# A change to a kernel

A Trainium2 kernel in Tile for eight cores. Each change is traced through the code before it is run; then its result is given, and at the end why.

## The reference

~~~python
import jax, jax.numpy as jnp
from jax import lax
import numpy as np
D_MODEL = 1024
BATCH = 1
SEQ = 512
DEPTH = 1
N_META = 16
CHUNK = 128
PAD = CHUNK - N_META
RET_HEADS = 4
RET_DK = D_MODEL // RET_HEADS
RET_DV = 2 * RET_DK
SB_HEADS = D_MODEL // 64
SB_DH = 64
D_FF = -(-8 * D_MODEL // (3 * 256)) * 256
ROPE_BASE = 10000.0
NORM_EPS = 1e-6
GN_EPS = 1e-5
PROJ_SPLIT = (
    RET_HEADS * RET_DK,
    RET_HEADS * RET_DK,
    RET_HEADS * RET_DV,
    RET_HEADS * RET_DV,
    SB_HEADS * SB_DH,
    SB_HEADS * SB_DH,
    SB_HEADS * SB_DH,
    D_MODEL,
    D_MODEL,
)
PROJ_WIDTH = sum(PROJ_SPLIT)
kernel_name = "hybrid_retention_stickbreaking_block"
def rmsnorm(x, g):
    xf = x.astype(jnp.float32)
    y = xf * lax.rsqrt(jnp.mean(xf * xf, axis=-1, keepdims=True) + NORM_EPS)
    return (y * g.astype(jnp.float32)).astype(x.dtype)
def rotary(x, pos):
    half = x.shape[-1] // 2
    inv = ROPE_BASE ** (-jnp.arange(half, dtype=jnp.float32) / half)
    ang = pos[:, None] * inv[None, :]
    cos, sin = jnp.cos(ang), jnp.sin(ang)
    x1, x2 = x[..., :half], x[..., half:]
    return jnp.concatenate([x1 * cos - x2 * sin, x1 * sin + x2 * cos], axis=-1)
def retention_chunkwise(q, k, v):
    B, H, Lp, dk = q.shape
    dv = v.shape[-1]
    n = Lp // CHUNK
    log_g = jnp.log1p(-(2.0 ** (-5.0 - jnp.arange(H, dtype=jnp.float32))))
    idx = jnp.arange(CHUNK, dtype=jnp.float32)
    diff = idx[:, None] - idx[None, :]
    decay = jnp.where(diff >= 0, jnp.exp(log_g[:, None, None] * jnp.maximum(diff, 0.0)), 0.0)
    zeta = jnp.exp(log_g[:, None] * (CHUNK - 1.0 - idx))[:, :, None]
    xi = jnp.exp(log_g[:, None] * (idx + 1.0))[:, :, None]
    g_chunk = jnp.exp(log_g * CHUNK)[:, None, None]
    qc = q.reshape(B, H, n, CHUNK, dk)
    kc = k.reshape(B, H, n, CHUNK, dk)
    vc = v.reshape(B, H, n, CHUNK, dv)
    scores = jnp.einsum('bhncd,bhnsd->bhncs', qc, kc) * decay[:, None]
    inner = jnp.einsum('bhncs,bhnse->bhnce', scores, vc)
    def step(state, inp):
        q_i, k_i, v_i = inp
        cross = jnp.einsum('bhcd,bhde->bhce', q_i, state) * xi
        state = g_chunk * state + jnp.einsum('bhsd,bhse->bhde', k_i, v_i * zeta)
        return state, cross
    s0 = jnp.zeros((B, H, dk, dv), jnp.float32)
    _, cross = lax.scan(step, s0, (qc.transpose(2, 0, 1, 3, 4), kc.transpose(2, 0, 1, 3, 4), vc.transpose(2, 0, 1, 3, 4)))
    out = inner + cross.transpose(1, 2, 0, 3, 4)
    return out.reshape(B, H, Lp, dv)
def head_groupnorm(y):
    mu = jnp.mean(y, axis=-1, keepdims=True)
    var = jnp.mean(jnp.square(y - mu), axis=-1, keepdims=True)
    return (y - mu) * lax.rsqrt(var + GN_EPS)
def stick_breaking(q, k, v):
    Lp, d = q.shape[2], q.shape[3]
    scale = d ** -0.5
    outs = []
    for i in range(Lp // CHUNK):
        lk = (i + 1) * CHUNK
        q_blk = q[:, :, i * CHUNK:lk]
        k_pre, v_pre = k[:, :, :lk], v[:, :, :lk]
        z = jnp.einsum('bhtd,bhsd->bhts', q_blk, k_pre) * scale
        t_pos = i * CHUNK + jnp.arange(CHUNK)
        s_pos = jnp.arange(lk)
        valid = (s_pos[None, :] < t_pos[:, None]) & (s_pos[None, :] >= PAD)
        log_not = jnp.where(valid, jax.nn.log_sigmoid(-z), 0.0)
        after = lax.cumsum(log_not, axis=3, reverse=True) - log_not
        a = jnp.where(valid, jnp.exp(jax.nn.log_sigmoid(z) + after), 0.0)
        outs.append(jnp.einsum('bhts,bhse->bhte', a, v_pre))
    return jnp.concatenate(outs, axis=2)
def hybrid_mixer(hn, w_in, w_ret_out, w_sb_out, w_out):
    B, L, _ = hn.shape
    dtype = hn.dtype
    proj = hn @ w_in
    rq, rk, rv, rg, sq, sk, sv, ga, gb = jnp.split(proj, list(np.cumsum(PROJ_SPLIT)[:-1]), axis=-1)
    def heads(t, h):
        t = t.reshape(B, L, h, -1).transpose(0, 2, 1, 3).astype(jnp.float32)
        return jnp.pad(t, ((0, 0), (0, 0), (PAD, 0), (0, 0)))
    def merge_heads(t):
        t = t[:, :, PAD:]
        return t.transpose(0, 2, 1, 3).reshape(B, L, -1)
    pos = jnp.arange(L + PAD, dtype=jnp.float32) - PAD
    q_r = rotary(heads(rq, RET_HEADS), pos) * (RET_DK ** -0.5)
    k_r = rotary(heads(rk, RET_HEADS), pos)
    y_ret = head_groupnorm(retention_chunkwise(q_r, k_r, heads(rv, RET_HEADS)))
    y_ret = (jax.nn.silu(rg.astype(jnp.float32)) * merge_heads(y_ret)).astype(dtype) @ w_ret_out
    y_sb = merge_heads(stick_breaking(heads(sq, SB_HEADS), heads(sk, SB_HEADS), heads(sv, SB_HEADS)))
    y_sb = y_sb.astype(dtype) @ w_sb_out
    merged = jax.nn.sigmoid(ga) * y_ret + jax.nn.sigmoid(gb) * y_sb
    return merged @ w_out
def swiglu(hn, w_ffn_in, w_ffn_out):
    a, b = jnp.split(hn @ w_ffn_in, 2, axis=-1)
    return (jax.nn.silu(a) * b) @ w_ffn_out
def setup_float32(seed: int = 0) -> dict:
    key = jax.random.key(0)
    ks = jax.random.split(key, 12)
    f32 = jnp.float32
    nrm = lambda k, shape, fan: jax.random.normal(k, shape, f32) * (fan ** -0.5)
    gain = lambda k: 1.0 + 0.02 * jax.random.normal(k, (DEPTH, D_MODEL), f32)
    return {
        "x": jax.random.normal(ks[0], (BATCH, SEQ, D_MODEL), f32),
        "meta_tokens": jax.random.normal(ks[1], (N_META, D_MODEL), f32),
        "w_in": nrm(ks[2], (DEPTH, D_MODEL, PROJ_WIDTH), D_MODEL),
        "w_ret_out": nrm(ks[3], (DEPTH, RET_HEADS * RET_DV, D_MODEL), RET_HEADS * RET_DV),
        "w_sb_out": nrm(ks[4], (DEPTH, SB_HEADS * SB_DH, D_MODEL), SB_HEADS * SB_DH),
        "w_out": nrm(ks[5], (DEPTH, D_MODEL, D_MODEL), D_MODEL),
        "w_ffn_in": nrm(ks[6], (DEPTH, D_MODEL, 2 * D_FF), D_MODEL),
        "w_ffn_out": nrm(ks[7], (DEPTH, D_FF, D_MODEL), D_FF),
        "norm_mix_pre": gain(ks[8]),
        "norm_mix_post": gain(ks[9]),
        "norm_ffn_pre": gain(ks[10]),
        "norm_ffn_post": gain(ks[11]),
    }
def reference_float32(x, meta_tokens, w_in, w_ret_out, w_sb_out, w_out, w_ffn_in, w_ffn_out,
              norm_mix_pre, norm_mix_post, norm_ffn_pre, norm_ffn_post):
    B = x.shape[0]
    meta = jnp.broadcast_to(meta_tokens.astype(x.dtype)[None], (B, N_META, x.shape[-1]))
    h = jnp.concatenate([meta, x], axis=1)
    for l in range(DEPTH):
        mix = hybrid_mixer(rmsnorm(h, norm_mix_pre[l]), w_in[l], w_ret_out[l], w_sb_out[l], w_out[l])
        h = h + rmsnorm(mix, norm_mix_post[l])
        ff = swiglu(rmsnorm(h, norm_ffn_pre[l]), w_ffn_in[l], w_ffn_out[l])
        h = h + rmsnorm(ff, norm_ffn_post[l])
    return h[:, N_META:]
_drawn_inputs = setup_float32
def setup_float32(seed=0):
    import zlib
    import numpy as np
    out = dict(_drawn_inputs(seed))
    spreads = {}
    factors = {'norm_mix_post': 3.466, 'norm_ffn_pre': 3.518, 'norm_ffn_post': 4.904}
    for name, (base, spread) in spreads.items():
        noise = np.random.default_rng([zlib.crc32(name.encode()), seed]).standard_normal(out[name].shape)
        drawn = base * np.exp(spread * noise) if base else spread * noise
        out[name] = __import__('jax').numpy.asarray(drawn.astype(out[name].dtype))
    for name, factor in factors.items():
        out[name] = (out[name] * factor).astype(out[name].dtype)
    return out
def setup_inputs():
    return {k: jnp.asarray(v).astype(jnp.bfloat16) for k, v in setup_float32(0).items()}
def reference(**inputs):
    out = reference_float32(**{k: v.astype(jnp.float32) for k, v in inputs.items()})
    return jax.tree.map(lambda v: v.astype(jnp.bfloat16), out)
~~~

## The kernel

This version passes the check below. Parts that the changes do not touch are left out, as marked.

~~~python
import numpy as np
import ml_dtypes
from concourse import mybir, bass
from concourse.libnrt import PhysicalAddress, get_dma_mask_from_physical, logical_to_physical_core_id
AF = mybir.ActivationFunctionType
ALU = mybir.AluOpType
BF = mybir.dt.bfloat16
F32 = mybir.dt.float32
ALL = [list(range(8))]
FAR = 1.0e30
def input_shard_spec():
    return {}
def _tables():
    bf = ml_dtypes.bfloat16
    half = 128
    inv = 10000.0 ** (-np.arange(half, dtype=np.float64) / half)
    pos = np.concatenate([np.arange(512) + 16, np.arange(16)]).astype(np.float64)
    ang = inv[:, None] * pos[None, :]
    rot = np.concatenate([np.cos(ang), np.sin(ang)], axis=1)
    decay = np.zeros((4, 128, 1024))
    s = np.arange(128)[:, None].astype(np.float64)
    t = np.arange(512)[None, :].astype(np.float64)
# ... lines 23 to 35 left out
def kernel(tc, ins, outs):
# ... lines 37 to 46 left out
    with contextlib.ExitStack() as es:
# ... lines 48 to 50 left out
        tags = {"scr": "kq", "xown": "xm", "th": "w_sq", "sqv": "w_sk", "sg": "w_sv", "kraw": "td", "sbr": "ysT", "gt": "td",
                "h2T": "wz", "s32": "xm", "xs": "t0", "xbuf": "t0", "h2allB": "t4", "w_qk": "t4", "w_fo1": "w_ro", "w_fo2": "w_so", "scr2": "hnT", "w_f": "spaT", "rallA": "t6", "rallB": "t7",
                "r1": "t6", "r2": "t7", "actA": "r3", "krc": "tb", "qrc": "tb", "krs": "tc", "qrs": "tc", "ysnd": "rot",
                "trawA": "skT", "trawB": "grawA", "accA": "tc", "accB": "qr", "rbA": "tb", "rbB": "tb"}
        def T(shape, dt, name):
            return pool.tile(shape, dt, name=name, tag=tags.get(name, name))
        def P(shape=(128, 512), dt=F32):
            return ps.tile(list(shape), dt, name="bank", tag="bank")
        load = nc.sync.dma_start
        def after(ld, other):
            tc.add_manual_dep(ld.ins, other.ins.name, mybir.DependencyInfo(mybir.DependencyClass.Sync, mybir.DependencyReason.DATA), reason="load after exchange")
# ... lines 62 to 67 left out
        gcol = T([16, 128], BF, "gcol")
        nc.scalar.dma_start(out=gcol[0:8, :], in_=ins["norm_mix_pre"][0, :].rearrange("(k p) -> k p", p=128))
        nc.scalar.dma_start(out=gcol[8:16, :], in_=ins["norm_ffn_pre"][0, :].rearrange("(k p) -> k p", p=128))
        xm = T([16, 1024], BF, "xm")
        ident, tri, nones, mask = (mats[:, i, :] for i in range(4))
# ... lines 73 to 75 left out
        def wload(name, col0, n, mult):
            t = T([128, 8, n], BF, name)
            load(out=t[:], in_=w_in[0, :, bass.ds(mult * n + col0, n)].rearrange("(k p) c -> p k c", p=128))
            return t
# ... lines 80 to 91 left out
        dec = T([128, 2, 512], BF, "dec")
        nc.gpsimd.memset(dec[:, 1, :], 0.0)
        load(out=dec[:, 0, :], in_=decay_d[bass.ds(head, 1), :, 0:512].rearrange("o p t -> p (o t)"))
        load(out=dec[:16, 1, :], in_=decay_d[bass.ds(head, 1), 0:16, 512:1024].rearrange("o p t -> p (o t)"))
        w_rg = wload("w_rg", 4096, 256, pid)
        w_g = T([128, 8, 256], BF, "w_g")
        load(out=w_g[:], in_=w_in[0, :, bass.ds(pid % 2 * 1024 + pid // 2 * 256 + 9216, 256)].rearrange("(k p) c -> p k c", p=128))
        xo = T([128, 2, 256], BF, "xo")
        gmf = T([128, 2, 256], BF, "gmf")
# ... lines 101 to 105 left out
        for i, g in enumerate(("norm_mix_post", "norm_ffn_post")):
            load(out=grow[4 * i:4 * i + 4, :], in_=ins[g][0, :].rearrange("(q c) -> q c", q=4))
        wz = T([128, 512], BF, "wz")
        nc.vector.memset(wz[:], 0.0)
        def warm(n):
            b = P()
            for i in range(n):
                nc.tensor.matmul(b[:], lhsT=wz[:, 0:128], rhs=wz[:], start=i == 0, stop=i == n - 1)
        mflat = mats[:].rearrange("p a b -> p (a b)")
        nc.gpsimd.memset(nones, -1.0)
        nc.gpsimd.memset(mflat[:, 512:704], 0.0)
        nc.gpsimd.memset(mflat[:, 576:592], -1.0)
        nc.gpsimd.memset(mflat[:, 672:688], -1.0)
        for i in (0, 32):
            nc.gpsimd.tensor_copy(mats[i:i + 16, 4, i:i + 16], mats[i:i + 16, 1, i:i + 16])
        quadm = T([128, 128], F32, "quadm")
        quad1 = T([128, 32], F32, "quad1")
# ... lines 123 to 126 left out
        nhalf = T([128, 8], F32, "nhalf")
        nc.gpsimd.memset(nhalf[:], -0.5)
        hnT = T([128, 8, 528], BF, "hnT")
        junk = T([128, 1024], BF, "junk")
        junk2 = T([128, 1024], BF, "junk2")
        gpf = T([128, 16], F32, "gpf")
        tiny = T([128, 1], F32, "tiny")
        nc.gpsimd.memset(tiny[:], 0.0)
        nc.scalar.activation(tiny[:], tiny[:], AF.Softplus)
        ssq = T([128, 5], F32, "ssq")
        nc.gpsimd.memset(ssq[:], 1.0)
        pts = [P((128, 2, 512), BF) for _ in range(4)]
        def square(eng, src, p, c):
            if eng == "a":
                nc.scalar.activation(junk[:p], src, AF.Square, accum_out=ssq[:p, c:c + 1])
            else:
                nc.vector.scalar_tensor_tensor(junk2[:p], src, 1.0, src, op0=ALU.mult, op1=ALU.mult, accum_out=ssq[:p, c:c + 1])
        ptg = P((128, 16), BF)
        gpre, gffn = gpf[:, 0:8], gpf[:, 8:16]
# ... lines 146 to 153 left out
        for k in korder:
            if k in (0, 1, 4):
                nc.scalar.activation(hnT[:, k, 0:512], pts[k // 2][:, k % 2, :], AF.Copy, scale=gpf[:, k:k + 1])
            else:
                nc.vector.tensor_scalar(hnT[:, k, 0:512], pts[k // 2][:, k % 2, :], gpf[:, k:k + 1], None, op0=ALU.mult)
# ... lines 159 to 164 left out
        def rest_of_norms():
            ptm = P((128, 8, 16), BF)
            for k in range(8):
                nc.tensor.transpose(ptm[:, k, :], xm[:, 128 * k:128 * k + 128], ident[:16, :16])
            nc.vector.tensor_tensor(hnT[:, :, 512:528], ptm[:], gpre.unsqueeze(2).to_broadcast([128, 8, 16]), op=ALU.mult)
            square("d", xs[:, 3, :], 128, 3)
            nc.vector.tensor_scalar(ms5[:], ssq[:], 1.0 / 1024, 1e-6, op0=ALU.mult, op1=ALU.add)
            nc.gpsimd.tensor_tensor(rs5[:], ms5[:], nhalf[:, 0:5], op=ALU.pow)
        def projT(w, lo, with_meta=False, ks=range(8)):
            b = P()
            for k in ks:
                nc.tensor.matmul(b[:], lhsT=w[:, k, lo:lo + 128], rhs=hnT[:, k, 0:512], start=k == ks[0], stop=k == ks[-1])
            m = None
            if with_meta:
                m = P((128, 16))
                for k in range(8):
                    nc.tensor.matmul(m[:], lhsT=w[:, k, lo:lo + 128], rhs=hnT[:, k, 512:528], start=k == 0, stop=k == 7)
            return b, m
        def vproj(w, n):
            b = P((128, 512 // n, n))
            for c in range(4):
                for k in range(8):
                    nc.tensor.matmul(b[:, c, :], lhsT=hnT[:, k, 128 * c:128 * c + 128], rhs=w[:, k, :], start=k == 0, stop=k == 7)
            return b
        def meta_T(w, lo, m):
            for k in range(8):
                nc.tensor.matmul(m, lhsT=w[:, k, lo:lo + 128], rhs=hnT[:, k, 512:528], start=k == 0, stop=k == 7)
        def halfproj(w, a, es=(0, 1), b=None, ks=range(8)):
            b = P((128, 2, 256)) if b is None else b
            for e in es:
                for k in ks:
                    nc.tensor.matmul(b[:, e, :], lhsT=w[:, k, 128 * e:128 * e + 128], rhs=hnT[:, k, 256 * a:256 * a + 256], start=k == 0, stop=k == 7)
            return b
        sent = {}
        def exchange(cc, n, dst, src, **pattern):
            sent[n] = cc, cc.remote_dma_broadcast_einops(dst, src, remote_sem=cc.sems[int(n[1:])], **pattern), dst
            return cc.last_trigger
        def receive(*ns):
            for n in ns:
                cc, i, dst = sent[n]
                cc.wait_inc(cc.sems[int(n[1:])], i, acquire=[dst])
        A2A = dict(rearrange="R p e S f -> S p R e f")
        own2 = lambda t: t.rearrange("p e (s f) -> p e s f", s=8)
        ysall = T([128, 8, 2, 32], BF, "ysall")
        sall = [T([128, 8, 32], F32, "sall" + n) for n in "AB"]
        uall = [T([128, 8, 2, 32], BF, "uall" + n) for n in "AB"]
        tall = [T([128, 8, 2, 32], BF, "tall" + n) for n in "AB"]
        kq = T([128, 2, 1056], BF, "kq")
        rvs, rvx, rvt = (T([128, 5], F32, n) for n in ("rvs", "rvx", "rvt"))
        cm1 = tc.collective(replica_groups=ALL, shared_outs=[t[:] for t in [ysall, uall[0], tall[0], sall[0], rvx]] + [kq[:, 1, :]], sems=6)
        cc1 = cm1.__enter__()
        bq, _ = projT(w_sq, 0, ks=korder)
        rest_of_norms()
        rsb = T([128, 512], F32, "rsb")
        bk, m = projT(w_sk, 0, True)
        bv = vproj(w_sv, 128)
        mv = P((128, 16))
        meta_T(w_sv, 0, mv[:])
        rhl = T([128, 2, 5], BF, "rhl")
        nc.vector.tensor_copy(rhl[:, 0, :], rs5[:])
        nc.vector.tensor_tensor(rhl[:, 1, :], rs5[:], rhl[:, 0, :], op=ALU.subtract)
        nc.vector.tensor_tensor(rsq[:], rs5[:], rs5[:], op=ALU.mult)
        br = P()
        brm = P((128, 16))
        for c in range(4):
            for i in range(2):
                nc.tensor.matmul(br[:, 128 * c:128 * c + 128], lhsT=rhl[:, i, c:c + 1].to_broadcast([128, 128]), rhs=ident, start=i == 0, stop=i == 1)
        for i in range(2):
            nc.tensor.matmul(brm[:], lhsT=rhl[:16, i, 4:5].to_broadcast([16, 128]), rhs=ident[:16, :16], start=i == 0, stop=i == 1)
        nc.scalar.activation(rsb[:], br[:], AF.Copy)
        rsbm = T([128, 16], F32, "rsbm")
        nc.scalar.activation(rsbm[:], brm[:], AF.Copy)
        sqT = T([128, 512], BF, "sqT")
        nc.vector.scalar_tensor_tensor(sqT[:], bq[:], 0.125, rsb[:], op0=ALU.mult, op1=ALU.mult)
# ... lines 239 to 241 left out
        svm = T([128, 64], BF, "svm")
        nc.gpsimd.memset(skm[:], 0.0)
        nc.gpsimd.memset(svm[:], 0.0)
        for t, b in ((skm, m), (svm, mv)):
            for h in range(2):
# ... lines 247 to 251 left out
        for i in range(2):
            b, m = projT(w_qk, 128 * i, True)
            nc.scalar.activation(kraw[:, i, 0:512], b[:], AF.Copy)
            nc.vector.tensor_copy(kraw[:, i, 512:528], m[:])
        svt = P((64, 128), BF)
        nc.tensor.transpose(svt[:], svm[:], ident)
        nc.scalar.activation(sv[:64, 0, :], svt[:], AF.Copy)
        tcos = T([128, 2, 528], BF, "krc")
        tsin = T([128, 2, 528], BF, "krs")
        own = kq[:, 0, :].rearrange("p (a t) -> p a t", a=2)
        kr = T([128, 2, 640], BF, "kr")
        qr = T([128, 2, 512], BF, "qr")
        nc.gpsimd.memset(kr[:, :, 528:640], 0.0)
        nc.vector.tensor_tensor(tcos[:], kraw[:], rot[:, 0:1, :].to_broadcast([128, 2, 528]), op=ALU.mult)
        nc.vector.tensor_tensor(tsin[:], kraw[:], rot[:, 1:2, :].to_broadcast([128, 2, 528]), op=ALU.mult)
        nc.vector.tensor_tensor(own[:, 0, :], tcos[:, 0, :], tsin[:, 1, :], op=ALU.subtract)
        rotated = nc.vector.tensor_tensor(own[:, 1, :], tcos[:, 1, :], tsin[:, 0, :], op=ALU.add)
        def phys(arm, r):
            return logical_to_physical_core_id(arm.logical - arm.logical % 8 + r, arm.node_id_4, trn_type="TRN2")
        def send(cc, n, arm, r, src, dst):
            pd = phys(arm, r)
            mask = get_dma_mask_from_physical(arm.pa.phys, pd)
            pa = PhysicalAddress.from_phys(pd)
            cc.remote_dma_fused([bass.RemoteDMATransfer(dma_engine_mask=mask, src=bass.Src(src), dst=bass.Dst(dst, rid=pa.rid, pnc=pa.pnc, write_sem=cc.sems[n].sem))])
        def lanes(arm, r, to):
            return bin(get_dma_mask_from_physical(phys(arm, r), phys(arm, to))).count("1")
        for arm in tc.SwitchCoreId([mybir.EngineType.Pool]):
            me = arm.logical % 8
            send(cc1, 1, arm, me ^ 1, kq[:, 0, :], kq[:, 1, :])
            cc1.wait_inc(cc1.sems[1], lanes(arm, me ^ 1, me), acquire=[kq[:, 1, :]])
        w_ro = T([128, 16, 1024], BF, "w_ro")
        w_so = T([128, 8, 1024], BF, "w_so")
        w_o = T([128, 8, 1024], BF, "w_o")
        w_fo = [T([128, 8, 1024], BF, "w_fo0")]
        wf = ins["w_ffn_out"][0].rearrange("(r q) c -> q r c", q=352)
        def rows(t, src, k0, n=4):
            return load(out=t[:, k0:k0 + n, :], in_=src[0, 128 * k0:128 * (k0 + n), :].rearrange("(k p) c -> p k c", p=128))
        vpid = nc.vector.partition_id()
        def kq_select():
            nc.vector.tensor_copy(kr[:, :, 0:528], kq[:, bass.ds(vpid % 2, 1), :].rearrange("p o (a t) -> p (o a) t", a=2))
            nc.vector.tensor_copy(qr[:], kq[:, bass.ds((vpid + 1) % 2, 1), :].rearrange("p o (a t) -> p (o a) t", a=2)[:, :, 0:512])
        def q0(j):
            return max(j - 1, 0) * 128
        def nrow(j):
            return 16 if j == 0 else 128
# ... lines 297 to 301 left out
        def view(t, h, j, lo, hi):
            i, c = where[h, j]
            return t[:, i, c + lo - q0(j):c + hi - q0(j)]
        def zmm(group, tiles, final):
            todo = [(t, e) for t, i in zip(tiles, group) for e in banks[i]]
            todo.sort(key=lambda te: te[1][2])
            for t, (h, j, lo) in todo:
                n = 512 - q0(j)
                k0 = 128 * (j - 1)
                nc.tensor.matmul(t[:, lo:lo + n], lhsT=skT[64 * h:64 * h + 64, k0:k0 + 128], rhs=sqT[64 * h:64 * h + 64, q0(j):512], start=lo == 0, stop=False)
            for t, (h, j, lo) in todo:
                nc.tensor.matmul(t[:, lo:lo + 128], lhsT=ident, rhs=mask, start=False, stop=final and (lo > 0 or j != 2))
        def soft(group):
            tiles = [P() for _ in group]
            zmm(group, tiles, True)
            for t, i in zip(tiles, group):
                nc.scalar.activation(sp[:, i, 0:wide[i]], t[:, 0:wide[i]], AF.Softplus)
        def zmeta(stop):
            t = P()
            nc.tensor.matmul(t[:64, :], lhsT=skm[:], rhs=sqT[:], start=True, stop=stop)
            return t
# ... lines 323 to 335 left out
        def attn(group):
            tiles = [P() for _ in group]
            zmm(group, tiles, False)
            for t, i in zip(tiles, group):
                for h, j, lo in banks[i]:
                    n = 512 - q0(j)
                    nc.tensor.matmul(t[:, lo:lo + n], lhsT=tri, rhs=sp[:, i, lo:lo + n], start=False, stop=j == 4)
                    if j < 4:
                        src, t0 = {1: (r2, 128), 2: (r3, 256), 3: (None, 384)}[j]
                        rhs = view(sp, h, 4, 384, 512) if src is None else src[:, h, t0:512]
                        nc.tensor.matmul(t[:, lo + t0 - q0(j):lo + n], lhsT=nones, rhs=rhs, start=False, stop=j != 2)
                nc.scalar.activation(aT[:, i, 0:wide[i]], t[:, 0:wide[i]], AF.Exp)
        def attn_meta():
            t = zmeta(False)
            nc.tensor.matmul(t[:64, :], lhsT=trim, rhs=sp[:64, 6, :], start=False, stop=False)
            for h in range(2):
                nc.tensor.matmul(t[:64, :], lhsT=nonem[h], rhs=r1[:, h, :], start=False, stop=h == 1)
            nc.scalar.activation(aT[:64, 6, :], t[:64, :], AF.Exp)
        marks = {}
        mso, rso, rsh, r2n, sso2, csum = (T([128, 2], F32, n) for n in ("mso", "rso", "rsh", "r2n", "sso2", "csum"))
        def own_norm():
            for a in range(2):
                nc.vector.scalar_tensor_tensor(junk2[:, 0:256], xo[:, a, :], 1.0, xo[:, a, :], op0=ALU.mult, op1=ALU.mult, accum_out=sso2[:, a:a + 1])
            bo = P((128, 2))
            nc.tensor.matmul(bo[:], lhsT=quadm[:], rhs=sso2[:], start=True, stop=True)
            nc.vector.tensor_scalar(csum[:], bo[:], 1024e-6, None, op0=ALU.add)
            nc.vector.tensor_scalar(mso[:], csum[:], 1.0 / 1024, None, op0=ALU.mult)
            nc.gpsimd.tensor_tensor(rso[:], mso[:], nhalf[:, 0:2], op=ALU.pow)
            nc.vector.tensor_scalar(rsh[:], rso[:], 0.5, None, op0=ALU.mult)
            nc.vector.scalar_tensor_tensor(r2n[:], rso[:], -1.0 / 512, rso[:], op0=ALU.mult, op1=ALU.mult)
        epsq = T([128, 1], F32, "epsq")
        nc.gpsimd.memset(epsq[:], 4096e-6)
        def own_rows():
            bgain = P((128, 2, 256))
            for a in range(2):
                nc.tensor.matmul(bgain[:, a, :], lhsT=qsel[a], rhs=grow[:], start=True, stop=True)
            nc.scalar.activation(gmf[:], bgain[:], AF.Copy, scale=32.0)
        rv = T([128, 5, 256], BF, "rv")
        nc.gpsimd.memset(rv[:, 0, :], 0.0)
        rvm = T([128, 2, 16], BF, "rvm")
        def rv_meta():
            m = P((128, 2, 16))
            for e in range(2):
                meta_T(w_rv, 128 * e, m[:, e, :])
            nc.scalar.activation(rvm[:], m[:], AF.Copy)
        def rv_meta_T():
            t = P((16, 256), BF)
            for e in range(2):
                nc.tensor.transpose(t[:, 128 * e:128 * e + 128], rvm[:, e, :], ident)
            nc.gpsimd.memset(rvs[:], 0.0)
            nc.scalar.activation(rv[:16, 0, :], t[:], AF.Copy, accum_out=rvs[:16, 0:1])
        def rv_mm(b, c, ks=range(8)):
            for k in ks:
                nc.tensor.matmul(b[:, c % 2, :], lhsT=hnT[:, k, 128 * c:128 * c + 128], rhs=w_rv[:, k, :], start=k == 0, stop=k == 7)
        def rv_copy(a, b):
            for i in range(2):
                c = 1 + 2 * a + i
                nc.scalar.activation(rv[:, c, :], b[:, i, :], AF.Copy, accum_out=rvs[:, c:c + 1])
        def rv_sums():
            for arm in tc.SwitchCoreId([mybir.EngineType.Pool]):
                me = arm.logical % 8
                send(cc1, 5, arm, me ^ 1, rvs[:], rvx[:])
                cc1.wait_inc(cc1.sems[5], lanes(arm, me ^ 1, me), acquire=[rvx[:]])
        def rv_center():
            nc.vector.tensor_tensor(rvt[:], rvs[:], rvx[:], op=ALU.add)
            nc.vector.tensor_scalar(rvt[:], rvt[:], -1.0 / 512, None, op0=ALU.mult)
            for c in range(5):
                n = 128 if c else 16
                nc.vector.tensor_scalar(rv[:n, c, :], rv[:n, c, :], rvt[:n, c:c + 1], None, op0=ALU.add)
        graw = [T([128, 2, 256], BF, "graw" + n) for n in "AB"]
        th = T([128, 2, 2, 256], BF, "th")
        sg = T([128, 2, 2, 256], BF, "sg")
        rsh_b = lambda a: rsb[:, 256 * a:256 * a + 256].unsqueeze(1).to_broadcast([128, 2, 256])
        def gate_raw(a, b, e=slice(0, 2)):
            bc = rsh_b(a)[:, e] if isinstance(e, slice) else rsb[:, 256 * a:256 * a + 256]
            marks['g', a] = nc.vector.tensor_tensor(graw[a][:, e], b[:, e], bc, op=ALU.mult)
            nc.scalar.activation(th[:, a, e], graw[a][:, e], AF.Tanh, scale=0.5)
        def gate_silu(a, e=slice(0, 2)):
            nc.vector.scalar_tensor_tensor(sg[:, a, e], th[:, a, e], 1.0, graw[a][:, e], op0=ALU.add, op1=ALU.mult)
        traw = [T([128, 2, 256], BF, "traw" + n) for n in "AB"]
        gt = T([128, 2, 256], F32, "gt")
        def merge_gate(a, b):
            nc.vector.tensor_tensor(gt[:], b[:], rsh_b(a), op=ALU.mult)
            marks["t", a] = nc.scalar.activation(traw[a][:], gt[:], AF.Tanh, scale=0.5)
            return exchange(*((cc2, "b7") if a else (cc1, "a2")), tall[a][:], own2(traw[a][:]), **A2A)
        sc = T([128, 5, 512], BF, "sc")
        parts = {0: [[(0, 0, 256), (1, 0, 256)], [(2, 128, 256)]],
                 1: [[(0, 256, 512), (1, 256, 512)], [(2, 256, 512), (3, 256, 512)], [(4, 384, 512)]]}
        ysnd = T([128, 2, 2, 256], BF, "ysnd")
        def scores_mm(a):
            for part in parts[a]:
                bank = P()
                lo = 0
                for j, t0, t1 in part:
                    k0 = 512 if j == 0 else 128 * (j - 1)
                    for i in range(2):
                        nc.tensor.matmul(bank[:, lo:lo + t1 - t0], lhsT=kr[:, i, k0:k0 + 128], rhs=qr[:, i, t0:t1], start=i == 0, stop=i == 1)
                    lo += t1 - t0
                yield part, bank
        def scores(a, banks):
            for part, bank in banks:
                lo = 0
                for j, t0, t1 in part:
                    n = t1 - t0
                    d = dec[:, 1, t0:t1] if j == 0 else dec[:, 0, t0 - q0(j):t1 - q0(j)]
                    marks['s', a] = nc.vector.scalar_tensor_tensor(sc[:, j, t0:t1], bank[:, lo:lo + n], rsq[:, (j + 4) % 5:(j + 4) % 5 + 1], d, op0=ALU.mult, op1=ALU.mult)
                    lo += n
        def ret_mm(a, between=None):
            bank = P((128, 2, 256))
            js = [(j, t0, t1) for part in parts[a] for j, t0, t1 in part]
            for e in range(2):
                for j, t0, t1 in js:
                    if between and (e, j) == (1, 3):
                        between()
                    nc.tensor.matmul(bank[:, e, t0 - 256 * a:t1 - 256 * a], lhsT=rv[:, j, 128 * e:128 * e + 128], rhs=sc[:, j, t0:t1], start=j == 0, stop=j == js[-1][0])
            return bank
        usnd = T([128, 2, 2, 256], BF, "usnd")
        sqv = T([128, 2, 2, 256], BF, "sqv")
        s32 = T([128, 2, 256], F32, "s32")
        def ret_copy(a, bank):
            marks['y', a] = nc.scalar.activation(ysnd[:, a], bank[:], AF.Copy)
            nc.scalar.activation(sqv[:, a], ysnd[:, a], AF.Square)
        def ret_send(a):
            marks['u', a] = nc.vector.tensor_tensor(usnd[:, a], ysnd[:, a], sg[:, a], op=ALU.mult)
            return exchange(*((cc2, "b6") if a else (cc1, "a3")), uall[a][:], own2(usnd[:, a]), **A2A)
        def sums_mm(a):
            b = P((128, 256))
            for e in range(2):
                nc.tensor.matmul(b[:], lhsT=nones, rhs=sqv[:, a, e, :], start=e == 0, stop=e == 1)
            nc.scalar.activation(s32[:, a], b[:], AF.Copy)
        def sums_send(a):
            sv_ = s32[:, a].rearrange("p (s f) -> p s f", s=8)
            return exchange(*((cc2, "b8") if a else (cc1, "a0")), sall[a][:], sv_, rearrange="R p S f -> S p R f")
        v4, rs1, dev4 = (T([128, 4], F32, n) for n in ("v4", "rs1", "dev4"))
        rs4 = T([128, 2, 4], F32, "rs4")
        pick = T([128, 8, 32], F32, "pick")
        def deviation(a):
            nc.vector.tensor_tensor(pick[:], sall[a][:], quad1[:].unsqueeze(1).to_broadcast([128, 8, 32]), op=ALU.mult)
            nc.vector.tensor_reduce(dev4[:], pick[:].rearrange("p (h r) f -> p h (r f)", r=2), op=ALU.add, axis=mybir.AxisListType.X)
            nc.vector.tensor_scalar(v4[:], dev4[:], r2n[:, a:a + 1], 1e-5, op0=ALU.mult, op1=ALU.add)
            nc.gpsimd.tensor_tensor(rs1[:], v4[:], nhalf[:, 0:4], op=ALU.pow)
            nc.vector.tensor_scalar(rs4[:, a, :], rs1[:], rsh[:, a:a + 1], None, op0=ALU.mult)
        def ro(a):
            acc = T([128, 256], F32, "acc" + "AB"[a])
            rb = T([128, 3, 256], BF, "rb" + "AB"[a])
            banks = []
            for g in range(2):
                b = P((128, 2, 256))
                for k in range(8 * g, 8 * g + 8):
                    for q in range(4):
                        nc.tensor.matmul(b[32 * q:32 * q + 32, k // 4 % 2, :], lhsT=uall[a][:, k // 2, k % 2, :], rhs=w_ro[:, k, 256 * q:256 * q + 256],
                                         start=k % 4 == 0, stop=k % 4 == 3, tile_position=(0, 32 * q))
                banks.append(b)
            scale = lambda h: rs4[:, a, h:h + 1]
            nc.vector.tensor_scalar(acc[:], banks[0][:, 0, :], scale(0), None, op0=ALU.mult)
            nc.vector.scalar_tensor_tensor(rb[:, 0, :], banks[0][:, 1, :], scale(1), acc[:], op0=ALU.mult, op1=ALU.add)
            for i in range(2):
                marks['rb', a] = nc.scalar.activation(rb[:, 1 + i, :], banks[1][:, i, :], AF.Copy, scale=scale(2 + i))
            return rb
        sbr = T([128, 2, 256], BF, "sbr")
        def sb_out(a):
            b = P((128, 256))
            for k in range(8):
                for q in range(4):
                    nc.tensor.matmul(b[32 * q:32 * q + 32, :], lhsT=ysall[:, k, a, :], rhs=w_so[:, k, 256 * q:256 * q + 256], start=k == 0, stop=k == 7, tile_position=(0, 32 * q))
            nc.scalar.activation(sbr[:, a, :], b[:], AF.Copy)
        def gated(dst, gate, a, pt):
            for j in range(2):
                nc.vector.scalar_tensor_tensor(dst.rearrange("p (q j) t -> p j q t", j=2)[:, j], tall[a][:, gate:8:2, j, :], 1.0,
                                               pt[:, j, :].rearrange("p (q t) -> p q t", q=4), op0=ALU.add, op1=ALU.mult)
        def scr_k(i):
            return scr[:, i, :].rearrange("p (k t) -> p k t", t=32)
        def sb_T(a):
            pt = P((128, 2, 128), BF)
            for j in range(2):
                nc.tensor.transpose(pt[:, j, :], sbr[:, a, 128 * j:128 * j + 128], ident)
            return pt
        def ro_T(a, rb):
            pt = P((128, 2, 128))
            for j in range(2):
                for i in range(3):
                    nc.tensor.matmul(pt[:, j, :], lhsT=rb[:, i, 128 * j:128 * j + 128], rhs=ident, start=i == 0, stop=i == 2)
            return pt
        def merge(a, pr, pb):
            gated(scr_k(a), 1, a, pb)
            gated(scr_k(2 + a), 0, a, pr)
            nc.vector.tensor_tensor(scr_k(4 + a), scr_k(2 + a), scr_k(a), op=ALU.add)
            return scr_k(4 + a)
        def wo(mT):
            b = P((128, 256))
            for k in range(8):
                for q in range(4):
                    nc.tensor.matmul(b[32 * q:32 * q + 32, :], lhsT=mT[:, k, :], rhs=w_o[:, k, 256 * q:256 * q + 256], start=k == 0, stop=k == 7, tile_position=(0, 32 * q))
            return b
        class Half:
            def __init__(self, a):
                self.a, self.n = a, "AB"[a]
                self.st = T([128, 3], F32, "st" + self.n)
                self.tmp = T([128, 256], F32, "tmp" + self.n)
                self.h1 = T([128, 256], F32, "h1" + self.n)
                self.sm = [T([128, 1], F32, f"sm{i}{self.n}") for i in range(7)]
            def sums(self, b):
                nc.vector.tensor_tensor(self.tmp[:], b[:], gmp, op=ALU.mult)
                nc.scalar.activation(junk[:, 0:256], b[:], AF.Square, accum_out=self.st[:, 0:1])
                nc.scalar.activation(junk[:, 256:512], self.tmp[:], AF.Square, accum_out=self.st[:, 1:2])
                nc.vector.scalar_tensor_tensor(junk2[:, 0:256], self.tmp[:], 2.0, xo[:, self.a, :], op0=ALU.mult, op1=ALU.mult, accum_out=self.st[:, 2:3])
            def quad(self):
                self.q = P((128, 3))
                nc.tensor.matmul(self.q[:], lhsT=quadm[:], rhs=self.st[:], start=True, stop=True)
            def rstd(self):
                nc.vector.tensor_scalar(self.sm[0][:], self.q[:, 0:1], 4096e-6, None, op0=ALU.add)
                nc.gpsimd.tensor_tensor(self.sm[1][:], self.sm[0][:], nhalf[:, 0:1], op=ALU.pow)
            def second(self):
                rs = self.sm[1][:, 0:1]
                nc.vector.tensor_copy(self.sm[6][:], self.q[:, 2:3])
                nc.vector.scalar_tensor_tensor(self.sm[2][:], self.q[:, 1:2], rs, self.sm[6][:], op0=ALU.mult, op1=ALU.add)
                nc.vector.scalar_tensor_tensor(self.sm[3][:], self.sm[2][:], rs, csum[:, self.a:self.a + 1], op0=ALU.mult, op1=ALU.add)
                nc.vector.tensor_scalar(self.sm[4][:], self.sm[3][:], 1.0 / 1024, 1e-6, op0=ALU.mult, op1=ALU.max)
                nc.gpsimd.tensor_tensor(self.sm[5][:], self.sm[4][:], nhalf[:, 0:1], op=ALU.pow)
                nc.vector.scalar_tensor_tensor(self.h1[:], self.tmp[:], rs, xo[:, self.a, :], op0=ALU.mult, op1=ALU.add)
            def normed(self):
                self.hn = scr[:, 6 + self.a, :]
                nc.vector.tensor_scalar(self.hn, self.h1[:], self.sm[5][:, 0:1], None, op0=ALU.mult)
            def spread(self, between=None):
                pt = P((128, 2, 128), BF)
                for j in range(2):
                    nc.tensor.transpose(pt[:, j, :], self.hn[:, 128 * j:128 * j + 128], ident)
                if between:
                    between()
                h2T = h2Ts[:, self.a, :].rearrange("p (k t) -> p k t", t=32)
                for j in range(2):
                    d = nc.vector.tensor_tensor(h2T.rearrange("p (q j) t -> p j q t", j=2)[:, j], pt[:, j, :].rearrange("p (q t) -> p q t", q=4),
                                            gffn.rearrange("p (q j) -> p j q", j=2)[:, j].unsqueeze(2).to_broadcast([128, 4, 32]), op=ALU.mult)
                marks['h', self.a] = d
                return exchange(cc2, f"b{self.a}", h2all[self.a], h2T, repeat="R p k f -> S p R k f")
            def ffn_mm(self, b3, ws=(0, 1), ks=range(8)):
                first = ws[0] == 0 and ks[0] == 0
                if b3 == 0 and first:
                    self.act = T([128, 3, 256], BF, "act" + self.n)
                    self.tha, self.sa = scr2[:, 4 + 3 * self.a:7 + 3 * self.a, :], scr2[:, 10 + 3 * self.a:13 + 3 * self.a, :]
                    nc.gpsimd.memset(self.act[96:128, 2, :], 0.0)
                n = 128 if b3 < 2 else 96
                if first:
                    self.banks = {**getattr(self, "banks", {}), b3: P((128, 2, 256))}
                b = self.banks[b3]
                for i in ws:
                    w = (w_fa, w_fb)[i]
                    for k in ks:
                        nc.tensor.matmul(b[:n, i, :], lhsT=w[:, k, 128 * b3:128 * b3 + n], rhs=h2all[self.a][:, :, k, :], start=k == 0, stop=k == 7)
            def ffn_act(self, b3):
                self.act_1(b3)
                return self.act_2(b3)
            def act_1(self, b3):
                n, b = (128 if b3 < 2 else 96), self.banks[b3]
                nc.scalar.activation(self.tha[:n, b3, :], b[:n, 0, :], AF.Tanh, scale=0.5)
                nc.vector.scalar_tensor_tensor(self.sa[:n, b3, :], self.tha[:n, b3, :], 1.0, b[:n, 0, :], op0=ALU.add, op1=ALU.mult)
            def act_2(self, b3):
                n, b = (128 if b3 < 2 else 96), self.banks.pop(b3)
                marks['act', self.a, b3] = nc.vector.tensor_tensor(self.act[:n, b3, :], self.sa[:n, b3, :], b[:n, 1, :], op=ALU.mult)
                av = self.act[:, b3, :].rearrange("p (s f) -> p s f", s=8)
                return exchange(cc2, f"b{(2, 9, 11)[b3] + self.a}", aall[self.a][b3], av, rearrange="R p S f -> S p R f")
            def ffn_out(self, b3s):
                if 0 in b3s:
                    self.fo = P((128, 256))
                for b3 in b3s:
                    n = 128 if b3 < 2 else 96
                    for r in range(8):
                        for q in range(4):
                            nc.tensor.matmul(self.fo[32 * q:32 * q + 32, :], lhsT=aall[self.a][b3][:n, r, :], rhs=w_fo[b3][:n, r, 256 * q:256 * q + 256],
                                             start=r == 0 and b3 == 0, stop=r == 7 and b3 == 2, tile_position=(0, 32 * q))
            def last_sums(self):
                nc.scalar.activation(junk[:, 0:256], self.fo[:], AF.Square, accum_out=self.st[:, 0:1])
                nc.vector.tensor_tensor(self.tmp[:], self.fo[:], gfp, op=ALU.mult)
            def last(self):
                self.q = P((128, 1))
                nc.tensor.matmul(self.q[:], lhsT=quadm[:], rhs=self.st[:, 0:1], start=True, stop=True)
                nc.scalar.activation(self.sm[0][:], self.q[:], AF.Sqrt, bias=epsq[:])
                nc.vector.reciprocal(self.sm[1][:], self.sm[0][:])
                own = rall[self.a]
                nc.vector.scalar_tensor_tensor(own[:, 0, :], self.tmp[:], self.sm[1][:, 0:1], self.h1[:], op0=ALU.mult, op1=ALU.add)
                for arm in tc.SwitchCoreId([mybir.EngineType.Pool]):
                    me = arm.logical % 8
                    if me:
                        send(cc2, 4 + self.a, arm, 0, own[:, 0, :], own[:, me, :])
                    else:
                        cc2.wait_inc(cc2.sems[4 + self.a], sum(lanes(arm, r, 0) for r in range(1, 8)), acquire=[own[:, 1:8, :]])
            def store(self, other=None):
                ov = outs[0][0].rearrange("(a r t) (q c) -> a q t r c", a=2, t=32, q=4)[self.a]
                for q in range(4):
                    d = load(out=ov[q], in_=rall[self.a][32 * q:32 * q + 32, :, :])
                    if other is not None:
                        after(d, other)
        wro = ins["w_ret_out"]
        rows(w_ro, wro, 0)
        rows(w_ro, wro, 4)
        after(rows(w_ro, wro, 8), rotated)
        rows(w_ro, wro, 12, 2)
        rows(w_ro, wro, 14, 2)
        w_so_l = lambda k, n, m: after(rows(w_so, ins["w_sb_out"], k, n), m)
        w_o_l = lambda k, n, m: after(rows(w_o, ins["w_out"], k, n), m)
        rv_meta()
        bs = [P((128, 2, 256)) for _ in range(2)]
        for c in range(4):
            rv_mm(bs[c // 2], c)
        rv_meta_T()
        rv_copy(0, bs[0])
        rv_copy(1, bs[1])
        rv_sums()
        gA = halfproj(w_rg, 0)
        kq_select()
        gate_raw(0, gA)
        scores(0, list(scores_mm(0)))
        rows(w_so, ins["w_sb_out"], 0, 2)
        w_so_l(2, 2, marks['s', 0])
        rows(w_so, ins["w_sb_out"], 4, 2)
        gate_silu(0)
        attn((0, 1, 2, 3))
        rv_center()
        yA = ret_mm(0)
        ret_copy(0, yA)
        ret_send(0)
        w_so_l(6, 2, marks['y', 0])
        attn((4, 5))
        attn_meta()
        sums_mm(0)
        sums_send(0)
        own_norm()
        own_rows()
        yb = P()
        nc.tensor.matmul(yb[:], lhsT=sv[:64, 0, :], rhs=aT[:64, 6, :], start=True, stop=False)
        for j in (1, 2, 3, 4):
            for h in range(2):
                nc.tensor.matmul(yb[64 * h:64 * h + 64, q0(j):512], lhsT=sv[:, j, 64 * h:64 * h + 64],
                                 rhs=view(aT, h, j, q0(j), 512), start=False, stop=j == 4)
        ysT = T([128, 2, 256], BF, "ysT")
        marks['ys'] = nc.vector.tensor_copy(ysT[:].rearrange("p a t -> p (a t)"), yb[:])
        ys_sent = exchange(cc1, "a4", ysall[:], own2(ysT[:]), **A2A)
        rows(w_o, ins["w_out"], 0, 1)
        w_o_l(1, 1, marks['ys'])
        receive("a3", "a0")
        deviation(0)
        tA = merge_gate(0, halfproj(w_g, 0))
        w_f = T([128, 2, 8, 352], BF, "w_f")
        w_fa, w_fb = w_f[:, 0], w_f[:, 1]
        wfl = lambda w, c: load(out=w, in_=ins["w_ffn_in"][0, :, bass.ds(pid * 352 + c, 352)].rearrange("(k p) c -> p k c", p=128))
        w_o_l(2, 2, marks['t', 0])
        w_o_l(4, 4, marks['t', 0])
        rbA = ro(0)
        after(wfl(w_fa, 0), marks['rb', 0])
        receive("a4", "a2")
        cm1.__exit__(None, None, None)
        sb_out(0)
        scr = T([128, 8, 256], BF, "scr")
        scores(1, list(scores_mm(1)))
        after(wfl(w_fb, 2816), marks['s', 1])
        pbA = sb_T(0)
        prA = ro_T(0, rbA)
        xbuf = T([128, 3584], BF, "xbuf")
        part = lambda lo, n, r: xbuf[:, lo:lo + n].rearrange(r, r=8, f=32)
        h2all = [part(0, 2048, "p (r k f) -> p r k f"), T([128, 8, 8, 32], BF, "h2allB")[:]]
        aall = [[part(2048 + 768 * a + 256 * i, 256, "p (r f) -> p r f") for i in range(3)] for a in range(2)]
        rall = [T([128, 8, 256], BF, "rall" + n)[:] for n in "AB"]
        for t in rall:
            nc.gpsimd.memset(t[:, 1:8, :], 0.0)
        cm2 = tc.collective(replica_groups=ALL, shared_outs=h2all + [t for p in aall for t in p] + rall + [uall[1][:], tall[1][:], sall[1][:]], sems=13)
        cc2 = cm2.__enter__()
        mA = merge(0, prA, pbA)
        gb_ = [halfproj(w_rg, 1, (0,)), None]
        wA = wo(mA)
        A, B = Half(0), Half(1)
        A.sums(wA)
        gate_raw(1, gb_[0], 0)
        gb_[1] = halfproj(w_rg, 1, (1,))
        yb_bank = ret_mm(1, A.quad)
        gate_raw(1, gb_[1], 1)
        A.rstd()
        gate_silu(1, 0)
        gate_silu(1, 1)
        A.second()
        ret_copy(1, yb_bank)
        ret_send(1)
        load(out=w_fo[0][:, 0:1, :], in_=wf[0:128, 0:1, :])
        after(load(out=w_fo[0][:, 1:2, :], in_=wf[0:128, 1:2, :]), marks['y', 1])
        A.normed()
        b = halfproj(w_g, 1, (0,))
        sums_mm(1)
        sums_send(1)
        halfproj(w_g, 1, (1,), b, range(3))
        h2Ts = T([128, 2, 256], BF, "h2T")
        hA = A.spread()
        after(load(out=w_fo[0][:, 2:4, :], in_=wf[0:128, 2:4, :]), marks['h', 0])
        halfproj(w_g, 1, (1,), b, range(3, 8))
        sb_out(1)
        receive("b6", "b8")
        deviation(1)
        tB = merge_gate(1, b)
        rbB = ro(1)
        after(load(out=w_fo[0][:, 4:8, :], in_=wf[0:128, 4:8, :]), marks['t', 1])
        scr2 = T([128, 16, 256], BF, "scr2")
        receive("b0")
        pbB = sb_T(1)
        A.ffn_mm(0, (0,))
        prB = ro_T(1, rbB)
        A.ffn_mm(0, (1,), range(4))
        receive("b7")
        mB = merge(1, prB, pbB)
        wB = wo(mB)
        A.ffn_mm(0, (1,), range(4, 8))
        B.sums(wB)
        A.ffn_mm(1, (0,))
        A.ffn_mm(1, (1,), range(1))
        B.quad()
        B.rstd()
        A.ffn_act(0)
        A.ffn_mm(1, (1,), range(1, 8))
        A.ffn_mm(2, (0,))
        A.ffn_mm(2, (1,))
        B.second()
        A.act_1(1)
        B.normed()
        A.act_2(1)
        w_fo.append(T([128, 8, 1024], BF, "w_fo1"))
        w_fo.append(T([128, 8, 1024], BF, "w_fo2"))
        wfo = lambda i, r0, n, k, m=4: load(out=w_fo[i][:n, k:k + m], in_=wf[r0:r0 + n, k:k + m])
        wfo(1, 128, 128, 0)
        wfo(1, 128, 128, 4, 2)
        after(wfo(1, 128, 128, 6, 2), marks['act', 0, 0])
        hB = B.spread()
        after(wfo(2, 256, 96, 0, 2), marks['h', 1])
        wfo(2, 256, 96, 2, 2)
        wfo(2, 256, 96, 4)
# ... lines 767 to 772 left out
        for b3 in range(3):
            B.ffn_mm(b3)
            B.ffn_act(b3)
        receive("b11")
# ... lines 777 to 792 left out
~~~

## The check

Each version is built for the chip and then run in the instruction-level simulator with its race detector on. The run must end, and the outputs must be finite and agree with the reference within bounds. A version can fail by a data race, a semaphore race, a deadlock, NaN or inf, wrong values, a read of memory that it has not written, or a refusal by the build. The simulator fills memory that was never written with NaN and refuses most reads of bytes that still belong to an earlier tile. Tile gives a tile its slot at its first write; tiles of one tag take their slots in the order in which the code first writes them, while other ready work may be reordered; a deadlock over slots is found when the kernel is built. The race detector takes semaphore waits and drains, with what follows from them, as order. Queue order serves between TensorE's matmuls and transposes, except in the row-tile case below; on another engine it does not order a compute instruction's write after an earlier compute instruction's read, whatever the distance. It also counts as data races, when nothing orders them, two engines on one PSUM bank and 32-partition quadrant, reads included; two matmuls from different row tiles of one tiling mode into one bank and quadrant; and two Pool instructions in which different Q7 cores both read or both write the same 16 partitions, the cores being counted from each operand's start partition. A wait on an engine's compute instruction covers its earlier compute instructions. Most reads of SBUF or PSUM bytes last written under another tensor's name are refused, padding included.

## Change 1, to the kernel above

~~~diff
--- before.py
+++ after.py
@@ -390,7 +390,7 @@
         def rv_copy(a, b):
             for i in range(2):
                 c = 1 + 2 * a + i
-                nc.scalar.activation(rv[:, c, :], b[:, i, :], AF.Copy, accum_out=rvs[:, c:c + 1])
+                marks['rv', a] = nc.scalar.activation(rv[:, c, :], b[:, i, :], AF.Copy, accum_out=rvs[:, c:c + 1])
         def rv_sums():
             for arm in tc.SwitchCoreId([mybir.EngineType.Pool]):
                 me = arm.logical % 8
@@ -462,7 +462,7 @@
             b = P((128, 256))
             for e in range(2):
                 nc.tensor.matmul(b[:], lhsT=nones, rhs=sqv[:, a, e, :], start=e == 0, stop=e == 1)
-            nc.scalar.activation(s32[:, a], b[:], AF.Copy)
+            marks['q', a] = nc.scalar.activation(s32[:, a], b[:], AF.Copy)
         def sums_send(a):
             sv_ = s32[:, a].rearrange("p (s f) -> p s f", s=8)
             return exchange(*((cc2, "b8") if a else (cc1, "a0")), sall[a][:], sv_, rearrange="R p S f -> S p R f")
@@ -474,6 +474,7 @@
             nc.vector.tensor_reduce(dev4[:], pick[:].rearrange("p (h r) f -> p h (r f)", r=2), op=ALU.add, axis=mybir.AxisListType.X)
             nc.vector.tensor_scalar(v4[:], dev4[:], r2n[:, a:a + 1], 1e-5, op0=ALU.mult, op1=ALU.add)
             nc.gpsimd.tensor_tensor(rs1[:], v4[:], nhalf[:, 0:4], op=ALU.pow)
+        def deviation2(a):
             nc.vector.tensor_scalar(rs4[:, a, :], rs1[:], rsh[:, a:a + 1], None, op0=ALU.mult)
         def ro(a):
             acc = T([128, 256], F32, "acc" + "AB"[a])
@@ -629,17 +630,18 @@
         rows(w_ro, wro, 0)
         rows(w_ro, wro, 4)
         after(rows(w_ro, wro, 8), rotated)
-        rows(w_ro, wro, 12, 2)
-        rows(w_ro, wro, 14, 2)
+        rows(w_ro, wro, 12, 1)
         w_so_l = lambda k, n, m: after(rows(w_so, ins["w_sb_out"], k, n), m)
         w_o_l = lambda k, n, m: after(rows(w_o, ins["w_out"], k, n), m)
         rv_meta()
         bs = [P((128, 2, 256)) for _ in range(2)]
-        for c in range(4):
+        for c in range(3):
             rv_mm(bs[c // 2], c)
+        rv_copy(0, bs[0])
         rv_meta_T()
-        rv_copy(0, bs[0])
+        rv_mm(bs[1], 3)
         rv_copy(1, bs[1])
+        after(rows(w_ro, wro, 13, 3), marks['rv', 1])
         rv_sums()
         gA = halfproj(w_rg, 0)
         kq_select()
@@ -647,14 +649,14 @@
         scores(0, list(scores_mm(0)))
         rows(w_so, ins["w_sb_out"], 0, 2)
         w_so_l(2, 2, marks['s', 0])
-        rows(w_so, ins["w_sb_out"], 4, 2)
+        rows(w_so, ins["w_sb_out"], 4, 4)
         gate_silu(0)
         attn((0, 1, 2, 3))
         rv_center()
         yA = ret_mm(0)
         ret_copy(0, yA)
         ret_send(0)
-        w_so_l(6, 2, marks['y', 0])
+        w_o_l(0, 2, marks['y', 0])
         attn((4, 5))
         attn_meta()
         sums_mm(0)
@@ -670,16 +672,16 @@
         ysT = T([128, 2, 256], BF, "ysT")
         marks['ys'] = nc.vector.tensor_copy(ysT[:].rearrange("p a t -> p (a t)"), yb[:])
         ys_sent = exchange(cc1, "a4", ysall[:], own2(ysT[:]), **A2A)
-        rows(w_o, ins["w_out"], 0, 1)
-        w_o_l(1, 1, marks['ys'])
+        w_o_l(2, 2, marks['q', 0])
+        w_o_l(4, 2, marks['ys'])
         receive("a3", "a0")
         deviation(0)
         tA = merge_gate(0, halfproj(w_g, 0))
+        deviation2(0)
         w_f = T([128, 2, 8, 352], BF, "w_f")
         w_fa, w_fb = w_f[:, 0], w_f[:, 1]
         wfl = lambda w, c: load(out=w, in_=ins["w_ffn_in"][0, :, bass.ds(pid * 352 + c, 352)].rearrange("(k p) c -> p k c", p=128))
-        w_o_l(2, 2, marks['t', 0])
-        w_o_l(4, 4, marks['t', 0])
+        w_o_l(6, 2, marks['t', 0])
         rbA = ro(0)
         after(wfl(w_fa, 0), marks['rb', 0])
         receive("a4", "a2")
@@ -729,6 +731,7 @@
         receive("b6", "b8")
         deviation(1)
         tB = merge_gate(1, b)
+        deviation2(1)
         rbB = ro(1)
         after(load(out=w_fo[0][:, 4:8, :], in_=wf[0:128, 4:8, :]), marks['t', 1])
         scr2 = T([128, 16, 256], BF, "scr2")
~~~

### Trace

1. Hunks in order.
 - `rv_copy`: records `marks['rv', a]`; operands unchanged (`rv`, `rvs` columns).
 - `sums_mm`: records `marks['q', a]`.
 - `deviation` is split; the `rs4` multiply becomes `deviation2`. Touches `rs1`, `rsh`, `rs4`.
 - Main block: `w_ro` loads become 12 (1 row block) and later 13 to 15 (3). The `rv_mm` loop covers c = 0..2, then `rv_copy(0, bs[0])`, `rv_meta_T()`, `rv_mm(bs[1], 3)`, `rv_copy(1, bs[1])`. Touches `bs`, `rv`, `rvs`, banks of tag "bank".
 - `w_so` loads 4 to 7 in one; `w_o` 0 to 1 after `marks['y', 0]`.
 - `w_o` 2 to 3 after `marks['q', 0]`, 4 to 5 after `marks['ys']`.
 - `deviation2(0)` after `merge_gate(0, ...)`; `w_o` 6 to 7 after `marks['t', 0]`.
 - `deviation2(1)` after `merge_gate(1, b)`.

2. Marks. Is each one set before use? `marks['rv', 1]` is set by `rv_copy(1, bs[1])`, one line above `rows(w_ro, wro, 13, 3)`. `marks['q', 0]` is set in `sums_mm(0)`, which precedes `w_o_l(2, 2, ...)`. `marks['y', 0]` comes from `ret_copy(0, yA)`, `marks['ys']` from the copy to `ysT`. In each loop the last instruction is kept (for `rv_copy(1)`, c = 4). No KeyError.

3. Coverage of the weights. `w_ro`: 0-3, 4-7, 8-11, then 12, then 13-15, which is 16 blocks. `w_so`: 0-1, 2-3, 4-7. `w_o`: 0-1, 2-3, 4-5, 6-7. The arithmetic of `rows` with n = 3 gives source rows 1664 to 2048, matching three blocks of 128. All blocks are written before `ro(0)`, `sb_out(0)` and `wo(mA)` in the code.

4. Can the new waits on the Sync queue form a cycle? The load of `w_ro` 13-15 waits for the ACT copy of `bs[1]`, which needs `w_rv` and `hnT`, both loaded or made earlier. The `w_o` 0-1 load waits for `ysnd`, which needs `ret_mm(0)`, `rv_center`, the `rvx` exchange on Pool and `sc`. None of these needs a load queued later. `marks['q', 0]` and `marks['ys']` need the attention, again no later load. `w_o` is not an entry in `tags` and no printed entry maps to it, so its earlier first write takes no other tile's slot. No cycle.

5. PSUM for the reordered projections. `bs[0]` is first written at c = 0, `bs[1]` at c = 2 into `b[:, 0, :]`, then the 16-row transpose bank `t`, then c = 3 writes `b[:, 1, :]` of `bs[1]` with `start=k == 0`. That start clears written-bits over the bank, not data, and the c = 2 group has already stopped, so its sums in columns 0-255 stay. `rv_copy(1, ...)` reads after both. The early `rv_copy(0, ...)` touches only `bs[0]`, whose two groups are complete. At most four of these banks are live; order of first writes agrees with the code.

6. `rvs` in the reordered block. Who writes it, in code order? Before the change: `rv_meta_T()` first ran `nc.gpsimd.memset(rvs[:], 0.0)` and its accumulator write to `rvs[:16, 0:1]`, then `rv_copy(0)` wrote columns 1 and 2, `rv_copy(1)` columns 3 and 4.
 After the change: `rv_copy(0, bs[0])` writes `rvs[:, 1:2]` (i = 0, c = 1) and `rvs[:, 2:3]` (i = 1, c = 2). Then `rv_meta_T()` issues `nc.gpsimd.memset(rvs[:], 0.0)` over all five columns. Then column 0 rows 0-15, then c = 3 and c = 4.
 Is there a line that restores columns 1 and 2? None: `rv_sums` sends `rvs[:]` next. Could scheduling run the memset first? The dependency on the earlier writes is a tracked write-after-write, so the memset is held behind both accumulator writes on every schedule. So there is no race, but columns 1 and 2 are zero deterministically.

7. Follow the zeros. Every core runs the same program, so the peer's half in `rvx[:, 1:3]` is zero too. `rv_center`: `rvt = rvs + rvx` gives 0 in columns 1 and 2, times -1/512 is still 0, and `rv[:n, c, :] + rvt[:n, c:c+1]` leaves chunks c = 1 and 2 (tokens 0 to 255) without their mean removed. Chunks 0, 3, 4 are centered.

8. Is the mean removed anywhere else? `ret_mm` is linear in `rv`; `ret_copy` squares `ysnd`; `deviation` takes only the sum of squares times `r2n`. There is no second mean path. The reference does `(y - mu)`. So for queries in tokens 0-255 nearly the whole `mu` stays in y, and for tokens 256 on a decaying part of it.

9. Size. A head's v row is 512 roughly independent values, so its mean is about 1/sqrt(512) = 0.044 of its spread; y inherits that ratio. The error is about 4.4 % rms of the group-normed output for half A, less for half B. It passes `sg`, `w_ro`, the gate and the post norm with gain 3.466, where the mixer output outweighs x, then the FFN with gain 4.904. That suggests around 3 % rms on tokens 0-255 and roughly 2 % over all, against well under 1 % from bf16 rounding. The values stay finite. The bounds are not printed, so this could fall under a loose one.

10. `deviation2`. `rs1` is written by the Pool power in `deviation(0)` and read in `deviation2(0)` before `deviation(1)` rewrites it. `rsh` comes from `own_norm`, earlier. `rs4[:, 0, :]` is written before `ro(0)` reads `scale(0)`; likewise half 1 before `ro(1)`. Between them `merge_gate` writes `gt`, `traw` and sends; it touches none of these. Tile supplies the Pool-to-Vector wait. Closed by the placement of `deviation2(a)` ahead of each `ro(a)`.

11. Exchange order. `rv_sums` still follows every `rvs` writer, and `receive` calls are unmoved, so the semaphore counts are as before.

12. Weighing. Loads, marks, banks and `deviation2` hold. The one certain fault is the whole-tile memset of `rvs` now behind `rv_copy(0, ...)`, which wipes two columns of sums and skips the mean removal for half the keys on all schedules. It gives finite, wrong values. The forecast is a failure by values, with the remaining doubt being only whether the bound is wide enough to admit a few percent.

Verdict before the run: it gives wrong values (chance of passing: 27 in 100).

### Result

The version gave wrong values.

~~~text
AssertionError: relative error 2.903768e-02 > 2e-2
assert 0.029037680714004446 < 0.02
~~~

## Trying a fix

Step 6 found it: `rv_meta_T()` clears all of `rvs` after `rv_copy(0, bs[0])` has filled columns 1 and 2. The missing means fit the error 2.903768e-02 against the bound 2e-2. The clear must precede every accumulator write; `rv_meta()`, called first, keeps the new order.

~~~diff
--- before.py
+++ after.py
@@ -378,4 +378,5 @@
             for e in range(2):
                 meta_T(w_rv, 128 * e, m[:, e, :])
+            nc.gpsimd.memset(rvs[:], 0.0)
             nc.scalar.activation(rvm[:], m[:], AF.Copy)
         def rv_meta_T():
@@ -383,5 +384,4 @@
             for e in range(2):
                 nc.tensor.transpose(t[:, 128 * e:128 * e + 128], rvm[:, e, :], ident)
-            nc.gpsimd.memset(rvs[:], 0.0)
             nc.scalar.activation(rv[:16, 0, :], t[:], AF.Copy, accum_out=rvs[:16, 0:1])
         def rv_mm(b, c, ks=range(8)):
~~~

With the clear in `rv_meta()`, columns 1 to 4 and the 16 meta rows of column 0 are written after it, and the other rows of column 0 stay zero. Tile orders the Pool write before the ACT writes. No tile, bank or semaphore count is added, and `rvs` shares its tag with no printed tile. The remaining risk is a second fault hidden by the wrong values; the checked loads and `deviation2` make that unlikely. Chance of passing: 93 in 100.

The patched version passed the check.

The pass confirms that the early clear of `rvs` closes the fault; it was not run on a chip. The patch cures it and keeps the early `rv_copy(0, bs[0])`, every moved load and `deviation2`; no order beyond the needed one is added. From the code, clearing just `rvs[:, 0:1]` inside `rv_meta_T` would also do, since `rv_copy` fills columns 1 to 4 on all partitions; that was not run.

## Why change 1 failed

The deciding rule is Tile's: overlapping writes of one tile keep the order of the code, whichever engines make them. It orders them but cannot tell that the later one erases sums still needed. In the kernel before the change `rv_meta_T()` stood before both `rv_copy` calls, and that alone protected columns 1 and 2. A chip would compute the same wrong sums, since the semaphores enforce that order there too; not run.

The trace in hindsight. Steps 6 and 7 decided it and hold; step 8 closed the other route. Step 9's 1/sqrt(512) = 0.044 recounts correctly, but its "roughly 2 % over all" was an estimate somewhat below the reported error, and it left open whether the bound would admit it. Step 4 is loose where it says that `marks['q', 0]` and `marks['ys']` "need the attention": the copy marked `marks['q', 0]` evacuates matmuls over `sqv`, which comes from `ret_copy(0, yA)`, so by its data only `marks['ys']` needs the attention's result. Its conclusion of no cycle stands, resting partly on left-out loads such as that of `w_rv`. The patched version passed with the loads, marks, banks and `deviation2` as the change left them, which agrees with step 12's weighing of those parts.

To carry over. When a call that writes part of a tile is moved across a helper, look inside the helper for any write that overlaps that part, such as a memset of the whole tile; Tile keeps the new order faithfully, and here the erased columns gave finite wrong values.
